# A change to a kernel

A Trainium2 kernel in raw Bass. Each change is traced through the code before it is run; then its result is given, and at the end why.

## The inputs

From the reference program:

~~~python
D_MODEL = 1024
BATCH = 1
SEQ = 256
DEPTH = 2
HEAD_DIM = 64
ROPE_THETA = 10000.0
A_Q_HEADS = 8
A_KV_HEADS = 2
A_WINDOW = 128
A_BLOCK = 128
B_Q_HEADS = 8
B_Q_RANK = 256
B_IDX_HEADS = 8
B_IDX_DIM = HEAD_DIM
B_TOPK_MAX = 256
B_QBLOCK = 128
C_HEADS = 16
C_BLOCK = 256
C_TOPK = 3
C_QCHUNK = 16
D_FF = 4 * D_MODEL
N_EVEN = (DEPTH + 1) // 2
N_ODD = DEPTH // 2
DN_ALPHA = (2 * DEPTH) ** 0.25
DN_BETA = (8 * DEPTH) ** -0.25
LN_EPS = 1e-5
RMS_EPS = 1e-6
AB_WIDTHS = (A_Q_HEADS * HEAD_DIM, A_KV_HEADS * HEAD_DIM, A_KV_HEADS * HEAD_DIM,
             B_Q_RANK, HEAD_DIM, HEAD_DIM, B_IDX_DIM, B_IDX_HEADS)
AB_IN_WIDTH = sum(AB_WIDTHS)
AB_MIX_WIDTH = (A_Q_HEADS + B_Q_HEADS) * HEAD_DIM
C_WIDTH = C_HEADS * HEAD_DIM
GRID_W = 64
NUM_MIXERS = 2
MIX_WIDTH = D_MODEL
A_HEADS = MIX_WIDTH // HEAD_DIM
A_WIN_ROWS = 8
A_WIN_COLS = 16
B_Q_HEADS_2 = MIX_WIDTH // HEAD_DIM
B_KV_HEADS = 4
B_QBLK = 128
ROPE_SECTION = HEAD_DIM // 2
PLE_DIM = 256
NORM_EPS = 1e-6
def setup_inputs(seed=0):
    out = dict(first_inputs(seed))
    for name, value in second_inputs(seed + 1).items():
        if name != "x":
            out[name + "_2"] = value
    return out
def setup_inputs(seed=0):
    import zlib
    import numpy as np
    out = dict(_drawn_inputs(seed))
    spreads = {}
    factors = {'ab_q_norm': 8.0,
     'ab_sinks': 8.0,
     'norm_g_2': 3.835,
     'a_rpb_2': 6.535,
     'b_q_norm_2': 8.0,
     'b_k_norm_2': 8.0,
     'ple_norm_g_2': 4.694}
    for name, (base, spread) in spreads.items():
        noise = np.random.default_rng([zlib.crc32(name.encode()), seed]).standard_normal(out[name].shape)
        drawn = base * np.exp(spread * noise) if base else spread * noise
        out[name] = __import__('jax').numpy.asarray(drawn.astype(out[name].dtype))
    for name, factor in factors.items():
        out[name] = (out[name] * factor).astype(out[name].dtype)
    return out
~~~

## The kernel

This version passes the check below. Parts that the changes do not touch are left out, as marked.

~~~python
from contextlib import ExitStack
import numpy as np
import concourse.bass as bass
from concourse import mybir
F32 = mybir.dt.float32
F32R = mybir.dt.float32r
BF16 = mybir.dt.bfloat16
I32 = mybir.dt.int32
U32 = mybir.dt.uint32
ALU = mybir.AluOpType
ACT = mybir.ActivationFunctionType
AX = mybir.AxisListType.X
P = 128
S = 256
T = S // P
D = 1024
KD = D // P
HD = 64
# ... lines 19 to 22 left out
RMS_EPS = 1e-6
# ... lines 24 to 26 left out
GRID = 64
# ... lines 28 to 39 left out
PAIRS_HELD = 3
# ... lines 41 to 80 left out
def make_plan(R):
    plan, tiles = [], []
    count = {"split": 0, "ada": 0, "sums": 0, "product": 0, "job": 0, "rows": 0, "cut": 0, "pair": 0, "index": 0, "gated": 0, "ssq": 0, "high": 0, "x": 0, "half": 0}
# ... lines 84 to 92 left out
    def rows():
        return tick("rows")
    def add(kind, **k):
        plan.append({"kind": kind, **k})
        return plan[-1]
# ... lines 98 to 109 left out
    def job(kind, pairs=None, **k):
        return add(kind, banks=banks(pairs), job=tick("job"), **k)
    def linear(w, c0, width, kc, lhs, end, between=None):
        return linears([(w, c0, width, kc, lhs, end)], between)[0]
    def opened(w, c0, width, kc, lhs, end, pairs=None):
# ... lines 115 to 128 left out
    def evicted(*items):
        return [(b, used + 1) for it in items for b, used in it["banks"]]
# ... lines 131 to 151 left out
    def split_rows(src, chunks, dst, wait, affine=None, halves=(0, 1), turned=None, after=None, pairs=None):
        for half in halves:
# ... lines 154 to 177 left out
        it = job("gate_row", pairs, s=s, how=how, after=value)
        summed[2] = it["job"]
        return it
    def turn(cols, slots, after, wait=0, shared=0, bank=7, engine="act"):
        return add("turn", cols=cols, slots=slots, after=after, wait=wait, shared=shared, engine=engine, banks=banks((bank,)), job=tick("job"))
# ... lines 183 to 189 left out
    def attention(spec):
# ... lines 191 to 193 left out
        def scores(p, turned, pairs=(2, 3)):
            mode, two = spec[2 * p][0], [i[1:] for i in spec[2 * p:2 * p + 2]]
# ... lines 196 to 198 left out
        def values(p, after=()):
# ... lines 200 to 205 left out
    def ada_tiles(n, bank=None):
# ... lines 207 to 230 left out
        it = add("columns", s=s, part=part, how=how, after=value, banks=bk[:1], job=tick("job"))
# ... lines 232 to 234 left out
    def mlp(layer, end):
# ... lines 236 to 241 left out
        def up(g, ada=()):
            for j in range(2):
                bk = banks()
                for h in range(2):
                    c0 = g * 1024 + j * 512 + h * 256
# ... lines 247 to 282 left out
        it = add("ln", s=s)
# ... lines 284 to 298 left out
    early = [job("turn_early", (4 + 2 * half, 5 + 2 * half), src="x", a=4 * half, n=4, dst="ht", wait=0,
# ... lines 300 to 332 left out
    scores, probs, values = attention([("window", h // 2, h % 2, 4 + h // 4, 640 + HD * (h // 4), h) for h in range(8)]
                                      + [("sparse", 8 + h // 2, h % 2, 6, 1088, 8 + h) for h in range(8)])
# ... lines 335 to 392 left out
    scores, probs, values = attention([("causal", h // 2, h % 2, 8 + h // 2, 2048 + HD * h, h) for h in range(16)])
# ... lines 394 to 397 left out
    def turn_pair(p, items, wait):
        turned[p] = turn([P * p, D + P * p], (p, 8 + p), evicted(*items), wait)
    pair[0] = 0
    q[0](0)
    q0 = q[0](1)
# ... lines 403 to 416 left out
    q1 = q[1](1)
# ... lines 418 to 454 left out
    def out_rows(i, steps, col):
# ... lines 456 to 469 left out
        for n in range(2):
            linear(R["ple_w_proj_2"][i], n * 512, 512, 2, "plt", ("tok", n * 512, 0.5, 512))
# ... lines 472 to 481 left out
    q, k, v = ([opened(w, c0 + j * 512, 512, KD, "ht", ("tok", c0 + j * 512, (0, 0), 512), None if j == 0 and c0 < 2 * D else (0, 1))
                for j in range(2)] for c0 in (0, D, 2 * D))
    g = [opened(w, 3 * D + j * 512, 512, KD, "ht", ("silu", 3 * D + j * 512, (0, 1), 512, j), (0, 1)) for j in range(2)]
    scores, probs, values = attention([("near", h // 2, h % 2, 8 + h // 2, 2048 + HD * h, h) for h in range(16)])
# ... lines 486 to 488 left out
    q0 = q[0](1)
# ... lines 490 to 493 left out
    bias_rows = count["rows"]
    v[0](0)
    turn_pair(0, (q0, k0), bias_rows)
    v0 = v[0](1)
    scores(0, [turned[0]])
    turn_pair(1, (q0, k0), bias_rows)
    q[1](0)
    scores(1, [turned[1]]), probs(0)
    turn_pair(2, (q0, k0), bias_rows)
    q1 = q[1](1)
    scores(2, [turned[2]]), values(0, (v0,)), probs(1)
    turn_pair(3, (q0, k0), bias_rows)
# ... lines 506 to 511 left out
    turn_pair(4, (q1, k1), bias_rows)
    v1 = v[1](1)
    scores(4, [turned[4]])
    turn_pair(5, (q1, k1), bias_rows)
    g[0](0)
    scores(5, [turned[5]]), probs(4)
    turn_pair(6, (q1, k1), bias_rows)
    g[0](1)
    scores(6, [turned[6]]), values(4, (v1,)), probs(5)
    turn_pair(7, (q1, k1), bias_rows)
# ... lines 522 to 529 left out
        y[1](0)
        split(1)
    out_rows(0, after_near, 3 * D)
    w = R["b_w_in_2"][0]
    def second_half():
        x_rows(VEC_B["norm_g"] + KD, 1)
# ... lines 536 to 550 stand in the diff
        turned[p] = turned[p + 1] = turn([P * p, P * (p + 1)], (p, p + 1), evicted(q0 if first else q1), q0_rows if first else q1_rows,
# ... lines 552 to 561 stand in the diff
    g[1](1)
    scores(2, [turned[2]]), values(0, (kv,)), probs(1)
    turn_two(4)
    scores(3, []), values(1), probs(2)
    turn_two(6)
    scores(4, [turned[4]]), values(2), probs(3)
# ... lines 568 to 578 left out
    add("final", ssq=count["ssq"], rows=tick("rows", 2))
    ordered = [i for i in plan if i["kind"] not in ("ada_sum", "ada_product", "ada_rows", "affine", "columns")]
    for it, after in zip(ordered, ordered[1:]):
# ... lines 582 to 584 left out
    assert count["ada"] == 12 * N_SUB
    split = [t for t in tiles if t["kind"] == "split"]
# ... lines 587 to 595 left out
    for t in order:
        slot = min(range(RAW_SLOTS), key=lambda i: (held[i]["turn"] if held[i] else -1, i))
        filled[slot] += 1
        t["slot"], t["full"], t["old"] = slot, 16 * filled[slot], held[slot]
        held[slot] = t
    return plan, order, split, [t for t in tiles if t["kind"] == "sums"], [t for t in tiles if t["kind"] == "product"]
def block_kernel(nc, R, out, toeplitz):
    plan, order, split, sum_tiles, product_tiles = make_plan(R)
    p_after = [2 * (max(i["g"] for i in plan if i["kind"] == "probs" and i["mode"] == mode) + 1) for mode in ("near", "full")]
    with ExitStack() as ctx:
        def sb(name, shape, dt=F32):
            return ctx.enter_context(nc.sbuf_tensor(name, shape, dt))
        def sem(name):
            return ctx.enter_context(nc.semaphore(name))
        x = sb("x", [P, T, D])
        u = sb("u", [P, T, D])
# ... lines 612 to 615 left out
        tok = sb("tok", [P, T, 4 * D])
        qkt = sb("qkt", [P, 16, S])
        near_bias = sb("near_bias", [P, 16, 6 * GRID])
        raw = sb("raw", [P, RAW_SLOTS, TILE])
        w_hi = sb("w_hi", [P, HIGH_SLOTS, TILE], F32R)
        full = sb("full", [P, 4, 512])
        probs = sb("probs", [P, 2, 2, T, S])
# ... lines 623 to 635 left out
        gain = sb("gain", [P, 2, HD])
# ... lines 637 to 640 left out
        small = sb("small", [P, 3, 16])
        bits = sb("bits", [P, 16], U32)
        rstd = sb("rstd", [P, 16])
        sinks = sb("sinks", [P, 2, 8])
        nmx = sb("nmx", [P, PAIRS_HELD, T, 2])
# ... lines 646 to 651 left out
        smask = sb("smask", [P, T, S], BF16)
        def over(owner, offset, name, shape, dt=F32):
            return nc.alloc_sbuf_tensor_at(name, shape, dt, offset=nc.lookup_mloc(owner).addr + offset)
        w_lo = over(raw, 0, "w_lo", [P, RAW_SLOTS, TILE], F32R)
        hid_hi = over(tok, 0, "hid_hi", [P, 2, KD, S], F32R)
        hid_lo = over(tok, 2 * KD * S * 4, "hid_lo", [P, 2, KD, S], F32R)
        g_row = over(near_bias, 0, "g_row", [P, D])
        b_row = over(near_bias, 4 * D, "b_row", [P, D])
        ada_sum = over(near_bias, 12 * D, "ada_sum", [P, 3, D])
        late_sum = over(qkt, 0, "late_sum", [P, 2, D])
        gate_row = over(near_bias, 8 * D, "gate_row", [P, D])
        score = over(plt_hi, 0, "score", [P, T, S])
        near_rev = over(qkt, 0, "near_rev", [P, 48, GRID])
        rpb_rows = over(qkt, 12 * D, "rpb_rows", [16, 7, 128])
        rpb_in_rows = over(probs_t, 0, "rpb_in_rows", [16, 7, 31])
        vec_rows = over(qkt, 4 * D, "vec_rows", [P, 2, P])
        early_consts = over(qkt, 8 * D, "early_consts", [P, N_CONST - N_KEPT])
        ax = over(near_bias, 8 * D, "ax", [P, 2, 2, T, HD])
# ... lines 670 to 675 stand in the diff
        assert nc.lookup_mloc(near_bias).dims[1] >= 24 * D
        bank = [ctx.enter_context(nc.psum_tensor(f"bank{b}", [P, 512], F32)) for b in range(8)]
        raw_in = [sem(f"raw_in{i}") for i in range(RAW_SLOTS)]
        const_in = sem("const_in")
        vec_in = sem("vec_in")
        x_in = sem("x_in")
# ... lines 682 to 691 left out
        low_done = sem("low_done")
        tile_done = sem("tile_done")
        half_done = sem("half_done")
        sums_done = sem("sums_done")
        product_done = sem("product_done")
        job_done = sem("job_done")
# ... lines 698 to 704 stand in the diff
        affine_ready = sem("affine_ready")
        resid_done = sem("resid_done")
        first_rows = sem("first_rows")
        x_ready = sem("x_ready")
        rms_ready = sem("rms_ready")
        ssq_ready = sem("ssq_ready")
# ... lines 711 to 725 left out
        pool_step = sem("pool_step")
# ... lines 727 to 739 left out
        def source(it, t, c):
            if it["src"] == "cq":
                return tok[:, t, 768 + c * P:768 + (c + 1) * P]
            if it["src"][0] == "p":
                return p_rows[:, t, c * P:(c + 1) * P]
            return sources[it["src"]][:, t, c * P:(c + 1) * P]
        def sums_of(it):
            return (late_sum if (it["s"], it["part"]) in LATE else ada_sum)[:, it["part"], :]
        def came(engine, it, t):
            if t == 0:
                engine.wait_ge(half_done, it["half"])
            else:
                engine.wait_ge(tile_done, it["tile"] + 1)
        def rope_products(ops, q, ta, tb, nh, cos, sin, groups, half):
            heads_of = "p (h d) -> p h d"
            ops.tensor_tensor(ta.rearrange(heads_of, h=nh), q, cos.unsqueeze(1).broadcast_to([P, nh, HD]),
                              ALU.mult)
            for a in range(2):
                qv = q.rearrange("p h (g a d) -> p h g a d", g=groups, a=2)[:, :, :, 1 - a, :]
                tv = tb.rearrange("p (h g a d) -> p h g a d", h=nh, g=groups, a=2)[:, :, :, a, :]
                sv = sin.rearrange("p (g a d) -> p g a d", g=groups, a=2)[:, :, a, :].unsqueeze(1).broadcast_to([P, nh, groups, half])
# ... lines 761 to 765 left out
        def parts(it):
            return (plt_hi, plt_lo) if it["dst"] == "plt" else (ht_hi, ht_lo)
        def head_cols(mode, t):
            return P * (t + 1) if mode in ("causal", "window", "sparse", "index") else S
# ... lines 770 to 776 left out
        def _(sp):
# ... lines 778 to 789 left out
            for r, t in enumerate(order):
# ... lines 791 to 800 left out
                dst = raw_tile(t).rearrange("p (k n) -> p k n", k=t["kc"])
                sp.dma_start(dst, t["view"]).then_inc(raw_in[t["slot"]], 16)
# ... lines 803 to 807 left out
        def _(pool):
            norms = [i for i in plan if i["kind"] == "ln"]
            tables = [i["rows"] for i in plan if i["kind"] == "bias_table"]
            def bias_rows():
# ... lines 812 to 818 left out
                for half in range(2):
                    pool.dma_start(toeplitz[half, :, :, :], rpb_rows[:, 1 - half:7 - half, :]).then_inc(pad_out, 16)
                pool.wait_ge(pad_out, 32)
                for i, part in enumerate((1, 0)):
                    if i:
                        pool.wait_ge(rows_ready, tables[0])
                    for half in range(2):
                        pool.dma_start(
                            near_rev[half * GRID:(half + 1) * GRID, :, :],
                            bass.AP(toeplitz, ((half * 2 + part) * 48) * 128 + 1, [[1, GRID], [128, 48], [1, GRID]]),
                        ).then_inc(bias_in[part], 16)
            pool.dma_start(sinks[:, 0, :], R["ab_sinks"][0].partition_broadcast(P)).then_inc(misc_in, 16)
            pool.dma_start(gain[:, 0, :], R["b_q_norm_2"][0].partition_broadcast(P)).then_inc(misc_in, 16)
            pool.dma_start(gain[:, 1, :], R["b_k_norm_2"][0].partition_broadcast(P)).then_inc(misc_in, 16)
            for s in range(N_SUB):
# ... lines 834 to 837 left out
                pool.dma_start(gate_row[:, :], R["ada_b"][s // 2, s % 2, 2 * D:3 * D].partition_broadcast(P)).then_inc(gate_in, 16)
# ... lines 839 to 845 left out
                    nc.gpsimd.tensor_tensor(x[:, t, :], u[:, t, :], g_row[:, :], ALU.mult).then_inc(pool_step, 1)
                    pool_steps[0] += 1
                    pool.wait_ge(pool_step, pool_steps[0])
                    nc.gpsimd.tensor_tensor(x[:, t, :], x[:, t, :], b_row[:, :], ALU.add).then_inc(resid_done, 1)
            for i in range(2):
                pool.wait_ge(probs_turned, p_after[i])
# ... lines 852 to 866 stand in the diff
            steps = [0]
            def link(ins):
                steps[0] += 1
                ins.then_inc(act_step, 1)
                act.wait_ge(act_step, steps[0])
            highs = [0]
# ... lines 873 to 876 left out
            def high_part(n):
                t = split[n]
                act.wait_ge(raw_in[t["slot"]], t["full"])
# ... lines 880 to 882 left out
            def squares(t, n):
                nc.scalar.activation(junk[:, :], x[:, t, n * 512:(n + 1) * 512], ACT.Square,
# ... lines 885 to 889 left out
            nc.scalar.activation(cs[:, 1, :], vec[:, VEC_A["c"]:VEC_A["c"] + KD], ACT.Tanh, scale=0.5).then_inc(tanh_ready, 1)
# ... lines 891 to 893 left out
            for it in plan:
# ... lines 895 to 899 left out
                elif kind == "low_rank":
                    for b, used in it["after"]:
                        act.wait_ge(bank_free[b], used)
                    for t in range(T):
                        nc.scalar.activation(junk[:, 0:256], tok[:, t, 768:1024], ACT.Square, accum_out=ssq[:, t, 0:1]).then_inc(ssq_ready, 1)
                        squared[0] += 1
                        act.wait_ge(ssq_ready, squared[0])
                elif kind == "turn_split":
# ... lines 908 to 915 left out
                    for c in range(m):
                        dst, ps = full[:, b % 4, c * S:(c + 1) * S], bank[b][:, c * S:(c + 1) * S]
                        k = it["a"] + c
                        if it["affine"] is None:
                            ins = nc.scalar.activation(dst, ps, ACT.Copy)
                        elif it["affine"][0] == "affine":
                            ins = nc.scalar.activation(dst, ps, ACT.Identity, scale=aff[:, it["affine"][1], 0, k:k + 1],
                                                       bias=aff[:, it["affine"][1], 1, k:k + 1])
                        else:
                            v = N_VEC_A + it["affine"][1] + k
                            ins = nc.scalar.activation(dst, ps, ACT.Copy, scale=vec[:, v:v + 1])
                    ins.then_inc(bank_free[b], 1)
                    act.wait_ge(bank_free[b], used + 1)
                    nc.scalar.activation(hi, full[:, b % 4, 0:m * S].rearrange("p (c s) -> p c s", c=m), ACT.Copy)\
# ... lines 930 to 942 left out
                elif kind in ("tokens", "hidden"):
# ... lines 944 to 948 left out
                    if end == "hidden":
# ... lines 950 to 953 left out
                        link(nc.scalar.activation(full[:, b, :], bank[b][:, :], ACT.Relu))
                        nc.scalar.activation(full[:, b, :], full[:, b, :], ACT.Square).then_inc(bank_free[b], 1)
                        act.wait_ge(bank_free[b], used + 1)
                        nc.scalar.activation(hid_hi[:, it["buf"], it["c0"]:it["c0"] + 2, :],
                                             full[:, b, :].rearrange("p (c s) -> p c s", c=2), ACT.Copy).then_inc(high_copied, 1)
                    elif end[0] in ("tok", "silu"):
                        c0, scale, width = end[1:4]
                        if isinstance(scale, tuple):
                            act.wait_ge(rms_ready, scale[0] + 1)
                        for t, (b, used) in enumerate(it["banks"]):
                            came(act, it, t)
                            value = rms[:, scale[0], scale[1], t:t + 1] if isinstance(scale, tuple) else scale
                            ins = nc.scalar.activation(tok[:, t, c0:c0 + width], bank[b][:, 0:width], ACT.Copy, scale=value)
# ... lines 967 to 972 stand in the diff
                            squares(t, end[1])
                    elif end[0] == "ple":
                        act.wait_ge(rms_ready, end[2] + 1)
                        for t, (b, used) in enumerate(it["banks"]):
                            came(act, it, t)
                            nc.scalar.activation(full[:, 2 * end[1] + t, :], bank[b][:, :], ACT.Tanh, scale=rms[:, end[2], 1, t:t + 1])\
                                .then_inc(bank_free[b], 1)
                        for t in range(T):
                            act.wait_ge(x_ready, it["x"] - T + t + 1)
                            squares(t, end[1])
                elif kind == "resid" and it["s"] == 3:
                    for t in range(T):
                        act.wait_ge(*((resid_done, T * 3 + 1) if t else (first_rows, 1)))
                        for n in range(2):
                            squares(t, n)
# ... lines 988 to 997 left out
                elif kind == "scores":
                    mode, g = it["mode"], it["g"]
                    for j in range(2):
                        b, _ = it["banks"][j]
                        r = g % PAIRS_HELD
                        if mode == "window":
# ... lines 1004 to 1006 left out
                        if g >= 2:
                            act.wait_ge(probs_turned, 2 * (g - 2) + j + 1)
                        if mode == "window":
                            hh = it["heads"][j][4]
                            nc.scalar.activation(sink_exp[:, r, :, j], nmx[:, r, :, j], ACT.Exp, bias=sinks[:, 0, hh:hh + 1])
# ... lines 1012 to 1018 stand in the diff
                    g = it["g"]
                    for j in range(2):
                        b, _ = it["banks"][j]
                        act.wait_ge(probs_turned, 2 * g + j + 1)
                        if g >= 1:
                            act.wait_ge(head_out, 2 * g + j - 1)
                        dst, n = turned_view(it["mode"], j)
                        nc.scalar.activation(dst, bank[b][:, 0:n], ACT.Copy).then_inc(bank_free[b], 1)
        @block.tensor
        def _(pe):
# ... lines 1029 to 1032 left out
            for it in plan:
# ... lines 1034 to 1041 left out
                elif kind == "ada_product":
# ... lines 1043 to 1049 left out
                    pe.wait_ge(raw_in[t["slot"]], t["full"])
                    w = raw_tile(t).rearrange("p (k n) -> p k n", k=2)
                    for i in range(2):
                        c = cs[:, 0, it["k"] + i:it["k"] + i + 1].broadcast_to([P, 32])
                        for half in range(2):
                            g = 32 * (2 * i + half)
                            mm = nc.tensor.matmul(bank[b][g:g + 32, :], c, w[:, i, half * 512:(half + 1) * 512],
# ... lines 1057 to 1073 left out
                elif kind == "gate_row":
# ... lines 1075 to 1079 left out
                    for n, (b, _) in enumerate(it["banks"]):
                        if it["how"] == "sums":
                            mm = nc.tensor.matmul(bank[b][:, :], const("ones").broadcast_to([P, P]), ada_sum[:, 2, n * 512:(n + 1) * 512],
# ... lines 1083 to 1087 left out
                elif kind == "turn_early" or kind == "turn_split" and not it.get("turned"):
# ... lines 1089 to 1091 left out
                    if it["wait"] and it["src"] != "xhat":
# ... lines 1093 to 1103 left out
                    if it["src"][0] == "p":
                        pe.wait_ge(p_in[it["src"][1]], 16)
# ... lines 1106 to 1113 left out
                elif kind == "turn":
                    enter(it["banks"])
                    enter(it["after"])
                    if it["shared"]:
                        pe.wait_ge(pool_rows, it["shared"])
# ... lines 1119 to 1126 left out
                elif kind == "tokens":
# ... lines 1128 to 1139 left out
                    for t, (b, _) in enumerate(it["banks"]):
                        dst = bank[b][:, 0:it["width"]]
# ... lines 1142 to 1149 left out
                elif kind == "hidden":
# ... lines 1151 to 1156 left out
                    for c in range(2):
                        dst = bank[b][:, c * S:(c + 1) * S]
# ... lines 1159 to 1166 left out
                elif kind in ("scores", "index"):
                    mode = it.get("mode", "index")
# ... lines 1169 to 1172 left out
                    for t in range(T):
# ... lines 1174 to 1178 left out
                        for j in range(2):
                            qc, half, kc = it["heads"][j][0:3]
# ... lines 1181 to 1188 left out
                    for mm in done:
                        mm.then_inc(index_scores if mode == "index" else scores_ready, 1)
                elif kind == "probs":
                    mode, g = it["mode"], it["g"]
# ... lines 1193 to 1203 left out
                elif kind == "values":
                    mode = it["mode"]
# ... lines 1206 to 1222 left out
        def _(dve):
            steps = [0]
            def link(ins):
                steps[0] += 1
                ins.then_inc(dve_step, 1)
                dve.wait_ge(dve_step, steps[0])
            def affine(at):
                shift, scale = mod[:, at, 0:KD], mod[:, at, KD:2 * KD]
# ... lines 1231 to 1253 left out
            def rsqrt(v, n):
                y, a, b = rstd[:, 0:n], small[:, 1, 0:n], small[:, 2, 0:n]
                link(nc.vector.tensor_scalar(bits[:, 0:n], v.bitcast(U32), 1, None, ALU.logical_shift_right))
                link(nc.vector.tensor_scalar(y.bitcast(U32), bits[:, 0:n], -1.0, RSQRT_MAGIC, ALU.mult, ALU.add))
                for _ in range(3):
                    link(nc.vector.tensor_tensor(a, y, y, ALU.mult))
                    link(nc.vector.scalar_tensor_tensor(b, a, -0.5, v, ALU.mult, ALU.mult))
                    link(nc.vector.scalar_tensor_tensor(y, b, 1.5, y, ALU.add, ALU.mult))
            def rope(it, cos, sin, groups, half, tiles=range(T)):
                for n, (col, nh, dup, step) in enumerate(it["what"]):
                    for t in tiles:
                        w = nh * HD
                        q = tok[:, t, col:col + nh * step].rearrange("p (h d) -> p h d", h=nh)[:, :, 0:HD]
                        ta, tb = tmp_a[:, 0:w], tmp_b[:, 0:w]
                        ins = rope_products(nc.vector, q, ta, tb, nh, cos(t), sin(t), groups, half)
                        link(ins)
                        if dup is None:
                            ins = nc.vector.tensor_tensor(tok[:, t, col:col + w], ta, tb, ALU.add)
                        else:
                            for r in range(2):
                                o = tok[:, t, dup:dup + 2 * w].rearrange("p (h r d) -> p h r d", h=nh, r=2)[:, :, r, :]
                                ins = nc.vector.tensor_tensor(o, ta.rearrange("p (h d) -> p h d", h=nh),
                                                              tb.rearrange("p (h d) -> p h d", h=nh), ALU.add)
                        if n == len(it["what"]) - 1 and t == tiles[-1]:
                            ins.then_inc(rows_ready, 1)
                            dve.wait_ge(rows_ready, it["rows"])
                        else:
                            link(ins)
            def projected(it):
                for b, used in it["after"]:
                    dve.wait_ge(bank_free[b], used)
# ... lines 1285 to 1315 left out
            for it in plan:
                kind = it["kind"]
                if kind == "ada_sum":
# ... lines 1319 to 1322 left out
                    dve.wait_ge(raw_in[ta["slot"]], ta["full"])
                    w = raw_tile(ta).rearrange("p (k n) -> p k n", k=2)
                    dst = sums_of(it)
# ... lines 1326 to 1333 left out
                elif kind == "columns":
# ... lines 1335 to 1337 left out
                    bias = vec[:, 3 * KD * it["s"] + at:3 * KD * it["s"] + at + KD]
                    dst, src = mod[:, it["s"], at:at + KD], bank[b][:, 0:KD]
                    if it["how"] == "rows":
                        dst, bias = (v.rearrange("p (c i) -> p i c", c=2) for v in (dst, bias))
                        src = src.rearrange("p (i c) -> p i c", c=2)
                    nc.vector.tensor_tensor(dst, src, bias, ALU.add).then_inc(bank_free[b], 1)
# ... lines 1344 to 1372 left out
                elif kind == "turn_split":
                    dve.wait_ge(job_done, it["job"])
                    hi_all, lo_all = parts(it)
                    if len(it["banks"]) > 1:
                        b, used = it["banks"][1]
                        c0 = it["a"] + 2
                        hi, lo = hi_all[:, c0:c0 + 2, :], lo_all[:, c0:c0 + 2, :]
                        for c in range(2):
                            k = it["a"] + 2 + c
                            dst, ps = full[:, b % 4, c * S:(c + 1) * S], bank[b][:, c * S:(c + 1) * S]
# ... lines 1383 to 1397 left out
                    c0 = it["a"]
# ... lines 1399 to 1405 left out
                elif kind in ("tokens", "hidden"):
# ... lines 1407 to 1411 left out
                    if end == "hidden":
# ... lines 1413 to 1416 left out
                        nc.vector.tensor_tensor(full[:, b, :], full[:, b, :], full[:, b, :], ALU.mult).then_inc(bank_free[b], 1)
# ... lines 1418 to 1436 left out
                    elif end[0] == "silu":
                        for t, (b, used) in enumerate(it["banks"]):
                            dve.wait_ge(bank_free[b], used + 1)
                            g = tok[:, t, end[1]:end[1] + 512]
                            link(nc.vector.scalar_tensor_tensor(g, full[:, 2 * end[4] + t, :], 1.0, g, ALU.add, ALU.mult))
# ... lines 1442 to 1447 left out
                    elif end[0] == "ple":
                        cols = slice(end[1] * 512, (end[1] + 1) * 512)
                        for t, (b, used) in enumerate(it["banks"]):
                            dve.wait_ge(bank_free[b], used + 1)
                            link(nc.vector.scalar_tensor_tensor(tmp_a[:, :], full[:, 2 * end[1] + t, :], 1.0, tok[:, t, cols], ALU.add, ALU.mult))
                            nc.vector.tensor_tensor(x[:, t, cols], x[:, t, cols], tmp_a[:, :], ALU.add).then_inc(x_ready, 1)
                            dve.wait_ge(x_ready, it["x"] - T + t + 1)
                elif kind == "ln":
                    for t in range(T):
                        link(nc.vector.bn_aggr(meanvar[:, t, :], stats[:, t, :, :]))
                    link(nc.vector.tensor_scalar(small[:, 0, 0:T], meanvar[:, :, 1], LN_EPS, None, ALU.add))
                    rsqrt(small[:, 0, 0:T], T)
                    for t in range(T):
                        nc.vector.tensor_scalar(u[:, t, :], u[:, t, :], meanvar[:, t, 0:1], rstd[:, t:t + 1],
# ... lines 1462 to 1468 left out
                elif kind in ("rms", "final"):
                    dve.wait_ge(ssq_ready, it["ssq"])
                    v = small[:, 0, 0:T]
                    link(nc.vector.tensor_tensor(v, ssq[:, :, 0], ssq[:, :, 1], ALU.add))
                    link(nc.vector.tensor_scalar(v, v, 1.0 / D, RMS_EPS, ALU.mult, ALU.add))
                    rsqrt(v, T)
                    if kind == "rms":
                        link(nc.vector.tensor_copy(rms[:, it["i"], 0, :], rstd[:, 0:T]))
                        nc.vector.tensor_scalar(rms[:, it["i"], 1, :], rstd[:, 0:T], 0.5, None, ALU.mult).then_inc(rms_ready, 1)
# ... lines 1478 to 1480 left out
                    for t in range(T):
                        nc.vector.scalar_tensor_tensor(u[:, t, :], x[:, t, :], rstd[:, t:t + 1], g_final[:, :], ALU.mult, ALU.mult)\
                            .then_inc(rows_ready, 1)
                        dve.wait_ge(rows_ready, it["rows"] - T + t + 1)
                elif kind == "low_rank":
                    dve.wait_ge(ssq_ready, it["ssq"])
                    v = small[:, 0, 0:T]
                    link(nc.vector.tensor_scalar(v, ssq[:, :, 0], 1.0 / 256, RMS_EPS, ALU.mult, ALU.add))
                    rsqrt(v, T)
                    for t in range(T):
                        ins = nc.vector.tensor_scalar(tok[:, t, 768:1024], tok[:, t, 768:1024], rstd[:, t:t + 1], None, ALU.mult)
                        if t == T - 1:
                            ins.then_inc(rows_ready, 1)
                            dve.wait_ge(rows_ready, it["rows"])
# ... lines 1495 to 1503 stand in the diff
                        q = tok[:, t, col:col + w]
                        link(nc.vector.tensor_tensor(tmp_a[:, 0:w], q, q, ALU.mult))
                        link(nc.vector.tensor_reduce(small[:, 0, t * nh:(t + 1) * nh], tmp_a[:, 0:w].rearrange("p (h d) -> p h d", h=nh), AX, ALU.add))
                    v = small[:, 0, 0:T * nh]
                    link(nc.vector.tensor_scalar(v, v, 1.0 / HD, RMS_EPS, ALU.mult, ALU.add))
# ... lines 1509 to 1522 stand in the diff
                        for t in range(T):
                            cs_t = const("axcos")[:, t * HD:(t + 1) * HD]
                            sn_t = const("axsin")[:, t * HD:(t + 1) * HD].rearrange("p (g a d) -> p g a d", g=2, a=2)
                            gv = gain[:, g, :].rearrange("p (g a d) -> p g a d", g=2, a=2)
# ... lines 1527 to 1533 stand in the diff
                        dve.wait_ge(resid_done, T * 3 + 1)
                    dve.wait_ge(bias_in[part], 32)
                    dst = near_bias[:, 8 * part:8 * part + 8, :].rearrange("p h (r k) -> p (h r) k", k=GRID)
                    nc.vector.tensor_tensor(dst, const("near").unsqueeze(1).broadcast_to([P, 48, GRID]), near_rev[:, :, ::-1], ALU.subtract)\
                        .then_inc(rows_ready, 1)
                    dve.wait_ge(rows_ready, it["rows"])
                elif kind == "index":
                    if it["p"] == 0:
                        link(nc.vector.tensor_scalar(iw[:, :, :], tok[:, :, 1216:1224], IW_SCALE, None, ALU.mult))
                    for j in range(2):
                        b, used = it["banks"][j]
                        i = it["heads"][j][3]
                        dve.wait_ge(bank_free[b], used + 1)
                        for t in range(T):
                            m = head_cols("index", t)
                            src, w = biased[:, j, t, 0:m], iw[:, t, i:i + 1]
                            if i == 0:
                                ins = nc.vector.tensor_scalar(score[:, t, 0:m], src, w, None, ALU.mult)
                            else:
                                ins = nc.vector.scalar_tensor_tensor(score[:, t, 0:m], src, w, score[:, t, 0:m], ALU.mult, ALU.add)
# ... lines 1554 to 1559 left out
                elif kind == "topk":
# ... lines 1561 to 1565 left out
                    if it["first"] == 12:
                        for t in range(T):
                            m = P * (t + 1)
                            link(nc.vector.tensor_scalar(smask[:, t, 0:m], score[:, t, 0:m], PICKED / 2, -MASKED, ALU.is_gt, ALU.mult))
                            own = smask[:, t, t * P:m]
# ... lines 1571 to 1574 left out
                elif kind == "scores":
                    mode, g = it["mode"], it["g"]
                    r = g % PAIRS_HELD
                    for j in range(2):
                        b, used = it["banks"][j]
                        hh = it["heads"][j][4]
                        dve.wait_ge(scores_ready, 2 * g + j + 1)
                        least = nmx[:, r, :, j]
                        if mode == "near":
                            if it["p"]:
                                dve.wait_ge(probs_ready, 2 * it["p"] + j - 1)
                            for t in range(T):
                                o = (2 - 2 * t) * GRID
                                ins = nc.vector.scalar_tensor_tensor(biased[:, j, t, :], bank[b][:, t * S:(t + 1) * S], -SCALE,
                                                                     near_bias[:, hh, o:o + S], ALU.mult, ALU.add)
                            ins.then_inc(bank_free[b], 1)
# ... lines 1591 to 1597 stand in the diff
                        if mode != "window":
                            ins.then_inc(negmax_ready, 1)
                    if mode == "window":
                        link(ins)
                        hh = it["heads"][0][4]
                        least = nmx[:, r, :, :]
                        nc.vector.tensor_tensor(least, least, sinks[:, 1, hh:hh + 2].unsqueeze(1).broadcast_to([P, T, 2]), ALU.min)\
                            .then_inc(band_ready, 1)
                elif kind == "values":
                    mode, g = it["mode"], it["g"]
                    r = g % PAIRS_HELD
                    b, used = it["banks"][0]
                    hh = it["heads"][0][4]
                    if it["p"] == 0 and mode in ("causal", "near"):
                        dve.wait_ge(resid_done, {"causal": 2 * T, "near": 3 * T + 1}[mode])
                    if mode == "window":
# ... lines 1614 to 1616 left out
                    o = u[:, :, hh * HD:(hh + 2) * HD].rearrange("p t (h d) -> p t h d", h=2)
                    nc.vector.tensor_tensor(o, bank[b][:, 0:T * P].rearrange("p (t h d) -> p t h d", t=T, h=2),
                                            rs[:, :, :].unsqueeze(3).broadcast_to([P, T, 2, HD]), ALU.mult).then_inc(bank_free[b], 1)
                    dve.wait_ge(bank_free[b], used + 1)
                elif kind == "gated":
                    for t in range(T):
                        o = u[:, t, it["half"] * 512:(it["half"] + 1) * 512]
                        nc.vector.tensor_tensor(o, o, tok[:, t, it["col"]:it["col"] + 512], ALU.mult).then_inc(gate_done, 1)
# ... lines 1625 to 1627 left out
def kernel(**inputs):
# ... lines 1629 to 1631 left out
    arrays, rows = {}, {}
    for name in _INS:
        a = np.ascontiguousarray(inputs[name])
        arrays[f"in_{name}"] = a
        rows[name] = nc.dram_tensor(f"in_{name}", a.shape, mybir.dt.from_np(a.dtype), kind="ExternalInput").ap()
    arrays["in_consts"] = constants()
    rows["consts"] = nc.dram_tensor("in_consts", (P, N_CONST), F32, kind="ExternalInput").ap()
    out = nc.dram_tensor("out_0", (1, S, D), F32, kind="ExternalOutput").ap()
# ... lines 1640 to 1643 left out
~~~

## The check

Each version is built for the chip and then run in the instruction-level simulator with its race detector on. The run must end, and the outputs must be finite and agree with the reference within bounds. A version can fail by a data race, a semaphore race, a deadlock, NaN or inf, wrong values, a read of memory that it has not written, or a refusal by the build. The simulator fills memory that was never written with NaN and refuses most reads of bytes that still belong to an earlier tile.

## Change 1, to the kernel above

~~~diff
--- before.py
+++ after.py
@@ -536,15 +536,18 @@
         norm_rms(2)
     pair[0] = 0
     kv, q0 = linears([(w, c0, 512, KD, "ht", ("tok", c0, (2, 0), 512)) for c0 in (1024, 0)], second_half)
-    add("qk_rope", what=[(1024, 4, 2560, HD)], gain="k", shared=0, rows=rows(), after=evicted(kv))
+    q0["squares"] = 0
+    add("k_rope", what=[(1024, 4, 2560, HD)], rows=rows(), after=evicted(kv))
     key_rows = count["rows"]
-    add("qk_rope", what=[(0, 8, None, HD)], gain="q", shared=1, rows=rows(), after=evicted(q0))
-    q0_rows = count["rows"]
     q1 = opened(w, 512, 512, KD, "ht", ("tok", 512, (2, 0), 512), (0, 1))
     g = [opened(w, (3 + j) * 512, 512, KD, "ht", ("silu", (3 + j) * 512, (2, 1), 512, j), (0, 1)) for j in range(2)]
     scores, probs, values = attention([("full", h // 2, h % 2, 8 + h // 4, 1280 + HD * (h // 4), h) for h in range(16)])
-    q1(0)
+    q1(0, 1)
+    add("q_rope", what=[(0, 8, None, HD)], half=0, rows=rows(), after=evicted(q0))
+    q0_rows = count["rows"]
     q1 = q1(1)
+    q1["squares"] = 1
+    add("q_scale", half=0)
     key_turned = [turn([2560 + P * (j + i) for i in range(2)], (8 + j, 9 + j), evicted(kv), key_rows, bank=6 + j // 2) for j in (0, 2)]
     def turn_two(p):
         first = p < 4
@@ -552,10 +555,11 @@
                                          shared=1 if first else 2)
     g[0](0)
     turn_two(0)
-    add("qk_rope", what=[(512, 8, None, HD)], gain="q", shared=2, rows=rows(), after=evicted(q1))
+    add("q_rope", what=[(512, 8, None, HD)], half=1, rows=rows(), after=evicted(q1))
     q1_rows = count["rows"]
     g[0](1)
     scores(0, key_turned + [turned[0]])
+    add("q_scale", half=1)
     turn_two(2)
     g[1](0)
     scores(1, []), probs(0)
@@ -670,6 +674,9 @@
         angle = over(biased, 0, "angle", [P, 3, T, HD])
         junk = over(probs, 4 * D, "junk", [P, 512])
         g_final = over(near_bias, 0, "g_final", [P, D])
+        q_square = over(near_bias, 12 * D, "q_square", [P, T, 512])
+        q_sum = over(smask, 0, "q_sum", [P, T, 8])
+        q_norm = over(smask, 2 * T * 8 * 4, "q_norm", [P, T, 16])
         p_rows = over(probs, 0, "p_rows", [P, T, S])
         pool_a = over(biased, 0, "pool_a", [P, 512])
         pool_b = over(biased, 2 * D, "pool_b", [P, 512])
@@ -698,7 +705,9 @@
         bank_free = [sem(f"bank_free{b}") for b in range(8)]
         high_copied = sem("high_copied")
         split_done = sem("split_done")
-        scaled = sem("scaled")
+        axes_ready = sem("axes_ready")
+        q_ready = sem("q_ready")
+        squares_ready = sem("squares_ready")
         pool_rows = sem("pool_rows")
         rows_ready = sem("rows_ready")
         silu_ready = sem("silu_ready")
@@ -852,15 +861,18 @@
                 pool.dma_start(p_rows[:, :, :], R["p_2"][i, 0].rearrange("(t p) d -> p t d", p=P)).then_inc(p_in[i], 16)
                 if i == 0:
                     for it in plan:
-                        if it["kind"] == "qk_rope" and it["shared"]:
-                            pool.wait_ge(scaled, it["shared"])
+                        if it["kind"] == "q_rope":
+                            for b, used in it["after"]:
+                                pool.wait_ge(bank_free[b], used)
+                            if it["half"] == 0:
+                                pool.wait_ge(axes_ready, 1)
                             q = tok[:, 1, it["what"][0][0]:it["what"][0][0] + 512]
                             rope_products(nc.gpsimd, q.rearrange("p (h d) -> p h d", h=8), pool_a[:, :], pool_b[:, :], 8, ax[:, 0, 0, 1, :], ax[:, 0, 1, 1, :], 2, HD // 4)\
                                 .then_inc(pool_step, 1)
                             pool_steps[0] += 1
                             pool.wait_ge(pool_step, pool_steps[0])
                             nc.gpsimd.tensor_tensor(q, pool_a[:, :], pool_b[:, :], ALU.add).then_inc(pool_rows, 1)
-                            pool.wait_ge(pool_rows, it["shared"])
+                            pool.wait_ge(pool_rows, it["half"] + 1)
                     pool.dma_start(g_final[:, :], R["final_norm_g_2"].partition_broadcast(P)).then_inc(final_in, 16)
         @block.scalar
         def _(act):
@@ -967,6 +979,11 @@
                             if end[0] == "silu":
                                 ins = nc.scalar.activation(full[:, 2 * end[4] + t, :], bank[b][:, :], ACT.Tanh, scale=value)
                             ins.then_inc(bank_free[b], 1)
+                            if "squares" in it:
+                                act.wait_ge(bank_free[b], used + 1)
+                                if it["squares"]:
+                                    act.wait_ge(q_ready, 1)
+                                nc.scalar.activation(q_square[:, t, :], tok[:, t, c0:c0 + width], ACT.Square).then_inc(squares_ready, 1)
                     elif end[0] == "y_rms":
                         for t, (b, used) in enumerate(it["banks"]):
                             act.wait_ge(bank_free[b], used + 1)
@@ -1012,7 +1029,8 @@
                         for t in range(T):
                             m = head_cols(mode, t)
                             src = biased[:, j, t, :] if mode == "near" else bank[b][:, t * S:t * S + m]
-                            ins = nc.scalar.activation(probs[:, g % 2, j, t, 0:m], src, ACT.Exp, bias=nmx[:, r, t, j:j + 1], scale=-1.0,
+                            by = q_norm[:, t, it["heads"][j][4]:it["heads"][j][4] + 1] if mode == "full" else -1.0
+                            ins = nc.scalar.activation(probs[:, g % 2, j, t, 0:m], src, ACT.Exp, bias=nmx[:, r, t, j:j + 1], scale=by,
                                                        accum_out=sums[:, r, t, j:j + 1])
                         ins.then_inc(probs_ready if mode == "near" else bank_free[b], 1)
                 elif kind == "probs":
@@ -1495,9 +1513,8 @@
                 elif kind == "rope":
                     projected(it)
                     rope(it, lambda t: cosr[:, t, :], lambda t: sinr[:, t, :], 1, HD // 2)
-                elif kind == "qk_rope":
+                elif kind == "k_rope":
                     projected(it)
-                    g = 0 if it["gain"] == "q" else 1
                     col, nh = it["what"][0][0:2]
                     w = nh * HD
                     for t in range(T):
@@ -1509,14 +1526,21 @@
                     rsqrt(v, T * nh)
                     for t in range(T):
                         q = tok[:, t, col:col + w].rearrange("p (h d) -> p h d", h=nh)
-                        ins = nc.vector.tensor_tensor(q, q, rstd[:, t * nh:(t + 1) * nh].unsqueeze(2).broadcast_to([P, nh, HD]), ALU.mult)
-                        if t == 0 or not it["shared"]:
-                            link(ins)
-                    if it["shared"]:
-                        ins.then_inc(scaled, 1)
-                        dve.wait_ge(scaled, it["shared"])
-                    rope(it, lambda t: ax[:, g, 0, t, :], lambda t: ax[:, g, 1, t, :], 2, HD // 4,
-                         range(1) if it["shared"] else range(T))
+                        link(nc.vector.tensor_tensor(q, q, rstd[:, t * nh:(t + 1) * nh].unsqueeze(2).broadcast_to([P, nh, HD]), ALU.mult))
+                    rope(it, lambda t: ax[:, 1, 0, t, :], lambda t: ax[:, 1, 1, t, :], 2, HD // 4)
+                elif kind == "q_rope":
+                    for t in range(T):
+                        dve.wait_ge(squares_ready, T * it["half"] + t + 1)
+                        link(nc.vector.tensor_reduce(q_sum[:, t, :], q_square[:, t, :].rearrange("p (h d) -> p h d", h=8), AX, ALU.add))
+                    nc.vector.tensor_scalar(small[:, 0, :], q_sum[:, :, :].rearrange("p t h -> p (t h)"), 1.0 / HD, RMS_EPS, ALU.mult, ALU.add)\
+                        .then_inc(q_ready, 1)
+                    dve.wait_ge(q_ready, it["half"] + 1)
+                    projected(it)
+                    rope(it, lambda t: ax[:, 0, 0, t, :], lambda t: ax[:, 0, 1, t, :], 2, HD // 4, range(1))
+                elif kind == "q_scale":
+                    rsqrt(small[:, 0, :], T * 8)
+                    dst = q_norm[:, :, 8 * it["half"]:8 * it["half"] + 8]
+                    link(nc.vector.tensor_scalar(dst, rstd[:, :].rearrange("p (t h) -> p t h", t=T), -1.0, None, ALU.mult))
                 elif kind == "axial_tables":
                     link(nc.vector.tensor_scalar(gain[:, 0, :], gain[:, 0, :], -SCALE, None, ALU.mult))
                     for g in range(2):
@@ -1527,7 +1551,11 @@
                             dst = ax[:, g, 1, t, :].rearrange("p (g a d) -> p g a d", g=2, a=2)
                             link(nc.vector.tensor_tensor(ax[:, g, 0, t, :], cs_t, gain[:, g, :], ALU.mult))
                             for a in range(2):
-                                link(nc.vector.tensor_tensor(dst[:, :, a, :], sn_t[:, :, a, :], gv[:, :, 1 - a, :], ALU.mult))
+                                ins = nc.vector.tensor_tensor(dst[:, :, a, :], sn_t[:, :, a, :], gv[:, :, 1 - a, :], ALU.mult)
+                                if g == 0 or t == 0 or a == 0:
+                                    link(ins)
+                    ins.then_inc(axes_ready, 1)
+                    dve.wait_ge(axes_ready, 1)
                 elif kind == "bias_table":
                     part = it["part"]
                     if part == 0:
@@ -1591,7 +1619,8 @@
                             dve.wait_ge(bank_free[b], used + 1)
                             ins = nc.vector.tensor_reduce(least, biased[:, j, :, :], AX, ALU.min)
                         elif mode == "full":
-                            ins = nc.vector.tensor_reduce(least, bank[b][:, :].rearrange("p (t k) -> p t k", t=T), AX, ALU.min)
+                            link(nc.vector.tensor_reduce(least, bank[b][:, :].rearrange("p (t k) -> p t k", t=T), AX, ALU.min))
+                            ins = nc.vector.scalar_tensor_tensor(least, least, -1.0, q_norm[:, :, hh], ALU.mult, ALU.mult)
                         else:
                             for t in range(T):
                                 ins = nc.vector.tensor_reduce(nmx[:, r, t, j:j + 1], bank[b][:, t * S:t * S + head_cols(mode, t)], AX, ALU.min)
~~~

### Trace

1. Hunks in order.
- Plan: `qk_rope` becomes `k_rope`, `q_rope` (half 0/1) and `q_scale` (half 0/1). `q0["squares"] = 0`, `q1["squares"] = 1`, and `q1(0, 1)` replaces `q1(0)`.
- Plan, second part: the half-1 `q_rope` goes after `turn_two(0)`, and its `q_scale` after `scores(0, ...)`.
- Memory: `q_square` over `near_bias` at 12*D; `q_sum` and `q_norm` over `smask`.
- Semaphores: `scaled` goes; `axes_ready`, `q_ready`, `squares_ready` come.
- Pool: waits on `bank_free` (and `axes_ready` for half 0) instead of `scaled`, then ropes `tok[:, 1, ...]` in place.
- ScalarE tokens: adds a Square of `tok[:, t, ...]` into `q_square`.
- ScalarE scores: mode `full` takes `q_norm` as scale.
- VectorE: new `k_rope`, `q_rope`, `q_scale` branches; `axial_tables` increments `axes_ready`; the `full` minimum is multiplied by the norm.

2. Plan order. Row counts are ticked for `k_rope`, `q_rope` 0, `q_rope` 1, in the order of the plan, so the `rows_ready` targets are increasing. `q_scale` 0 precedes `scores(0, ...)`, and `q_scale` 1 precedes `scores(4, ...)`, the first pair that uses heads 8 and 9. What the second argument of `q1(0, 1)` means is in left-out lines (115 to 128).

3. Aliased space. `near_bias` holds 16*384*4 = 24576 bytes = 24*D. `q_square` takes 2*512*4 = 4096 bytes, 12288 to 16384. `ax` takes 2*2*2*64*4 = 2048 bytes from 8192, ending at 10240; `g_final` takes 0 to 4096. None of the three overlap. Does the write hit live near-bias heads 8 to 10? ScalarE's q0 tokens wait for `rms_ready` at 3, which VectorE increments after its `near` scores in its own linked stream. That wait closes it. `smask` is 2*256*2 = 1024 bytes; `q_sum` takes 0 to 64 and `q_norm` 128 to 256, so they fit and are disjoint. The readers of the sparse mask belong to the first attention, two sublayers earlier; their lines are partly left out.

4. Arithmetic. Rope is linear per head, so an unnormalised q gives bank values `-SCALE*score/rstd`. The minimum is `least * -1 * q_norm` with `q_norm = -rstd`, thus `rstd*min`. The exponential is `exp(src*(-rstd) + rstd*min)`, equal to the old value because rstd is positive. `hh` and `it["heads"][j][4]` are both the head number, since `i[1:]` of the spec puts `h` at index 4. Values agree.

5. Operands. The `by` operand is `q_norm[:, t, h:h+1]`, a `[P, 1]` fp32 SBUF operand. The Trainium skill page on ScalarE says scale may be a per-partition pointer operand, so it is legal. `scalar_tensor_tensor(least, least, -1.0, q_norm[:, :, hh], ...)` has `[P, 2]` operands in SBUF, all at partition 0. The `tensor_reduce` before it is linked, so the read of `least` is ordered. The final instruction carries `negmax_ready`, which orders ScalarE's `q_norm` read as well.

6. State kept between `q_rope` and `q_scale`. `small[:, 0, :]` is written with `q_ready` and waited for. Between half 0 and its `q_scale` stands only `q1(1)`; between half 1 and its `q_scale` stand `g[0](1)` and `scores(0, ...)`. The printed silu and full-score code of VectorE uses neither `small` nor `rstd`. The halves do not mix: `q_scale` 0 finishes, linked, before `q_rope` 1 on the same engine.

7. Reuse of `q_square`. For q1, ScalarE waits `q_ready >= 1`. VectorE increments it only after both reduces of half 0, each linked. The targets `T*half + t + 1` give 1, 2 then 3, 4, and ScalarE alone increments `squares_ready`. Could the wait hang? VectorE's half-0 `q_rope` waits for squares 1 and 2, from q0 tokens, which stand earlier in the plan than q1's second call. No cycle appears in the printed lines.

8. `axes_ready`. The last instruction (g=1, t=1, a=1) skips `link` and increments `axes_ready` once; all others are linked. Pool's wait for 1 therefore covers `ax[:, 0, ...]`. Half 1 relies on Pool's earlier wait. This closes.

9. Who else touches raw q in `tok`? The new ScalarE sequence for q0, t = 1 is:
- `nc.scalar.activation(tok[:, t, c0:c0 + width], ...)`, then `ins.then_inc(bank_free[b], 1)`;
- `act.wait_ge(bank_free[b], used + 1)`;
- `nc.scalar.activation(q_square[:, t, :], tok[:, t, c0:c0 + width], ACT.Square).then_inc(squares_ready, 1)`.
The Square reads `tok[:, 1, 0:512]` after the `bank_free` increment.

10. VectorE ropes `range(1)`, that is t = 0 only, and it waits for `squares_ready` at 1 and 2 first. Its write of `tok[:, 0, 0:512]` is ordered behind the Square.

11. Pool ropes t = 1. Its waits are `for b, used in it["after"]: pool.wait_ge(bank_free[b], used)`, with `used` already the incremented target from `evicted`, and `axes_ready` 1. Then come the products into `pool_a`/`pool_b`, the `pool_step` wait, and `nc.gpsimd.tensor_tensor(q, pool_a[:, :], pool_b[:, :], ALU.add)`, which overwrites `tok[:, 1, 0:512]`. Is the Square of t = 1 finished by then? The `bank_free` target is met by the evicting activation, one instruction before the Square. `axes_ready` comes from the tables on VectorE and says nothing of it. `pool_step` is Pool's own. The earlier `probs_turned` wait in Pool is on the near attention.

12. Did another wait supply this before? The removed `pool.wait_ge(scaled, it["shared"])` followed VectorE's square and scaling of both tiles, so it ordered Pool after all readers of raw q. The replacement orders Pool only after the writer of raw q. No `squares_ready` or `q_ready` wait stands on Pool's side.

13. Half 1 repeats it: q1's Square at t = 1 reads `tok[:, 1, 512:1024]`, and Pool waits on q1's `bank_free` only. There the Square waits on `q_ready` first, so it may start even later than its eviction, while Pool proceeds. The Trainium skill overview states that engines run in parallel and synchronise only through semaphores, so the two products in front of Pool's write are time, not an order.

14. Would the likely delay change the class? Pool's two product groups probably last longer than one Square of 512 columns, so values would usually be right. The defect is a read and a write of the same SBUF bytes on two engines that no semaphore orders, which a race detector looks for. If the detector needed actual overlap in time, the run could get through.

15. Forecast. The ranking has one fault: the unordered ScalarE Square read of `tok[:, 1, ...]` against Pool's in-place rope write, met first at half 0. Arithmetic, aliases, VectorE ordering and counts close in the printed lines. The left-out meaning of `q1(0, 1)` is a lesser doubt. A data race is the expected first failure.

Verdict before the run: it fails with a data race (chance of passing: 17 in 100).

### Result

The version failed with a data race.

~~~text
RaceCondition: Single-core race (core 0)
WRITE(tok) without proper synchronization with prior op READ(tok) which is Activation instruction #511, but this WRITE is only synchronized with Activation instructions through #510.
Prior Instruction I-1777 : ACT Activation wait:S[bank_free3]>=47 out=[dt.float32@q_square_67_set+512:[[1024, 128], [1, 512]]] in=[dt.float32@tok_set+4096:[[8192, 128], [1, 512]], 0, 1, 0] func=ActivationFunctionType.Square  update:S[squares_ready]++1
Current Instruction I-540 :  PL TensorTensor wait:S[pool_step]>=10 out=[dt.float32@tok_set+4096:[[8192, 128], [1, 512]]] in=[dt.float32@pool_a_71_set:[[512, 128], [1, 512]], dt.float32@pool_b_72_set:[[512, 128], [1, 512]]] op=AluOpType.add  update:S[pool_rows]++1
~~~

## Trying a fix

Steps 11 to 13 found it: I-1777 is the Square at t = 1, Activation #511, while Pool's I-540 is ordered only through #510, the eviction. Pool needs `squares_ready` at T * (half + 1), 2 then 4, before its in-place add; the products only read q.

~~~diff
--- before.py
+++ after.py
@@ -872,4 +872,5 @@
                             pool_steps[0] += 1
                             pool.wait_ge(pool_step, pool_steps[0])
+                            pool.wait_ge(squares_ready, T * (it["half"] + 1))
                             nc.gpsimd.tensor_tensor(q, pool_a[:, :], pool_b[:, :], ALU.add).then_inc(pool_rows, 1)
                             pool.wait_ge(pool_rows, it["half"] + 1)
~~~

The wait covers both Squares of each half, so the add follows the last reader of raw q. Increments 3 and 4 follow the two already counted on ScalarE, so no semaphore race should arise. ScalarE's only new wait, `q_ready`, needs nothing from Pool, so no cycle appears. The remaining risk is a second fault hidden by the first, in the aliased `smask` and `near_bias` space or in left-out lines such as the meaning of `q1(0, 1)`. Chance of passing: 84 in 100.

The patched version passed the check.

The pass confirms that the wait before the add closes the race, with nothing else hidden behind it in this check; the patched version was not run on a chip. It cures the fault: the add may no longer overlap the tile-1 Square, while the products still may. No part of the change is given up, and no other printed place needs mending. The forecast's "ScalarE's only new wait, `q_ready`" is false: the change also adds `act.wait_ge(bank_free[b], used + 1)`, which needs nothing from Pool either.

## Why change 1 failed

An in-place overwrite must be ordered after every reader of the old bytes, and a count raised by their writer covers no read issued after it. The rule comes from the message; the Trainium skill's architecture page agrees that engines synchronize only through semaphores. Before the change, the `scaled` wait stood behind VectorE's square and scaling of raw q. On a chip nothing forbids the late read, which would give wrong norms.

The trace in hindsight. The forecast of the trace was right. Steps 9 to 12 decided it. Step 3 is false in "two sublayers earlier": the causal and the near attention both stand in the plan between the first attention and the full one, so the first lies further back; the forecast does not rest on it. Step 13 is false in that the `q_ready` wait may delay the tile-1 Square: ScalarE has already passed that wait at t = 0, before it evicts tile 1, so at t = 1 it adds no delay. The missing order at half 1 is real all the same. Steps 2, 3 and 7 rested partly on left-out lines (`q1(0, 1)`, the sparse mask's readers, the tokens' places). The patched version settles those doubts for the check, since it adds only the wait. Step 14's doubt, whether the detector needs overlap in time, is answered: the message argues from synchronization counts. Step 13's half-1 race was not reported separately; the added wait for 4 covers it, but no run tested that half alone.

To carry over. When a change adds a reader after the instruction that signals a buffer, or drops an old wait, check that every engine other than the reader's that overwrites that buffer is ordered after each reader, by a wait on the reader's own semaphore or on a count raised after that reader has finished.
